# A change to a kernel

A Trainium2 kernel in raw Bass. Each change is traced through the code before it is run; then its result is given, and at the end why.

## The inputs

From the reference program:

~~~python
D_MODEL = 1024
BATCH = 1
SEQ = 512
DEPTH = 2
SWA_Q_HEADS = 8
SWA_KV_HEADS = 2
SWA_HEAD_DIM = 64
WINDOW = 128
ROT_DIM = SWA_HEAD_DIM // 4
ROPE_THETA = 500000.0
GDN_HEADS = 4
GDN_HEAD_DIM = 128
CONV_K = 4
GDN_CHUNK = 64
RET_HEADS = 4
RET_QK_DIM = 256
RET_V_DIM = 512
RET_CHUNK = 128
XPOS_THETA = 10000.0
N_GROUPS = 4
EXPERTS_PER_GROUP = 8
N_EXPERTS = N_GROUPS * EXPERTS_PER_GROUP
TOP_K = 2
D_EXPERT = 512
MOE_BLOCK = 128
EPS = 1e-6
SWA_Q_W = SWA_Q_HEADS * SWA_HEAD_DIM
SWA_KV_W = SWA_KV_HEADS * SWA_HEAD_DIM
GDN_W = GDN_HEADS * GDN_HEAD_DIM
EVEN_SPLITS = (SWA_Q_W, SWA_KV_W, SWA_KV_W, 3 * GDN_W, GDN_W, GDN_HEADS, GDN_HEADS)
EVEN_IN = SWA_Q_W + 2 * SWA_KV_W + 4 * GDN_W + 2 * GDN_HEADS
EVEN_MIX = SWA_Q_W + GDN_W
RET_QK_W = RET_HEADS * RET_QK_DIM
RET_V_W = RET_HEADS * RET_V_DIM
ODD_SPLITS = (RET_QK_W, RET_QK_W, RET_V_W, RET_V_W)
ODD_IN = 2 * RET_QK_W + 2 * RET_V_W
ODD_MIX = RET_V_W
kernel_name = 'hybrid_swa_gdn_retention_hmoe'
def setup_inputs(seed: int = 0) -> dict:
    key = jax.random.key(seed)
    ks = jax.random.split(key, 24)
    f32 = jnp.float32
    n_even = (DEPTH + 1) // 2
    n_odd = DEPTH // 2
    def normal(k, shape, scale):
        return jax.random.normal(k, shape, f32) * scale
    def gain(k, shape):
        return 1.0 + 0.02 * jax.random.normal(k, shape, f32)
    dt = jnp.exp(jax.random.uniform(ks[5], (n_even, GDN_HEADS), f32, np.log(1e-3), np.log(1e-1)))
    return {
        'x': normal(ks[0], (BATCH, SEQ, D_MODEL), 1.0),
        'ln_mix_even': gain(ks[1], (n_even, D_MODEL)),
        'w_in_even': normal(ks[2], (n_even, D_MODEL, EVEN_IN), D_MODEL ** -0.5),
        'conv_w_even': normal(ks[3], (n_even, CONV_K, 3 * GDN_W), CONV_K ** -0.5),
        'a_log_even': jnp.log(jax.random.uniform(ks[4], (n_even, GDN_HEADS), f32, 1.0, 16.0)),
        'dt_bias_even': dt + jnp.log(-jnp.expm1(-dt)),
        'q_gain_even': gain(ks[6], (n_even, SWA_HEAD_DIM)),
        'k_gain_even': gain(ks[7], (n_even, SWA_HEAD_DIM)),
        'sinks_even': normal(ks[8], (n_even, SWA_Q_HEADS), 1.0),
        'gdn_gain_even': gain(ks[9], (n_even, GDN_HEAD_DIM)),
        'w_out_even': normal(ks[10], (n_even, EVEN_MIX, D_MODEL), EVEN_MIX ** -0.5),
        'ln_mix_odd': gain(ks[11], (n_odd, D_MODEL)),
        'w_in_odd': normal(ks[12], (n_odd, D_MODEL, ODD_IN), D_MODEL ** -0.5),
        'w_out_odd': normal(ks[13], (n_odd, ODD_MIX, D_MODEL), ODD_MIX ** -0.5),
        'ln_ffn': gain(ks[14], (DEPTH, D_MODEL)),
        'w_router_group': normal(ks[15], (DEPTH, D_MODEL, N_GROUPS), D_MODEL ** -0.5),
        'b_router_group': normal(ks[16], (DEPTH, N_GROUPS), 0.01),
        'w_router_expert': normal(ks[17], (DEPTH, D_MODEL, N_EXPERTS), D_MODEL ** -0.5),
        'b_router_expert': normal(ks[18], (DEPTH, N_EXPERTS), 0.01),
        'w_gate': normal(ks[19], (DEPTH, N_EXPERTS, D_MODEL, D_EXPERT), D_MODEL ** -0.5),
        'w_up': normal(ks[20], (DEPTH, N_EXPERTS, D_MODEL, D_EXPERT), D_MODEL ** -0.5),
        'w_down': normal(ks[21], (DEPTH, N_EXPERTS, D_EXPERT, D_MODEL), D_EXPERT ** -0.5),
    }
def setup_inputs(seed=0):
    import zlib
    import numpy as np
    out = dict(_drawn_inputs(seed))
    spreads = {}
    factors = {'k_gain_even': 2.751}
    for name, (base, spread) in spreads.items():
        noise = np.random.default_rng([zlib.crc32(name.encode()), seed]).standard_normal(out[name].shape)
        drawn = base * np.exp(spread * noise) if base else spread * noise
        out[name] = jnp.asarray(drawn.astype(out[name].dtype))
    for name, factor in factors.items():
        out[name] = (out[name] * factor).astype(out[name].dtype)
    return out
~~~

## The kernel

This version passes the check below. Parts that the changes do not touch are left out, as marked.

~~~python
from contextlib import ExitStack
import numpy as np
import concourse.bass as bass
from concourse import mybir
F32 = mybir.dt.float32
F32R = mybir.dt.float32r
I32 = mybir.dt.int32
ALU = mybir.AluOpType
ACT = mybir.ActivationFunctionType
AX = mybir.AxisListType.X
P = 128
D = 1024
# ... lines 13 to 70 left out
def program(nc, x, ln_mix_even, w_in_even, conv_w_even, a_log_even, dt_bias_even, q_gain_even, k_gain_even,
# ... lines 72 to 79 left out
    with ctx:
# ... lines 81 to 229 left out
        def norm_pool(pool, ph, step, tiles=range(NT)):
# ... lines 231 to 367 left out
            pe.wait_ge(sg("a_proj_out"), 8)
            for n in range(5):
                gproj_pe(pe, n)
            pe.wait_ge(sg("a_rope"), 1)
            pe.wait_ge(sg("d_conv_ready"), 1)
            for t in range(NT):
                b = PB[2 + t % 2]
                if t >= 2:
                    pe.wait_ge(sg("a_qt_out"), t - 1)
                for j in range(4):
                    pe.transpose(b[:, j * P:(j + 1) * P], QKv[:, t, j * P:(j + 1) * P], ident)
                pe.transpose(PB[6][:, t * P:(t + 1) * P], QKv[:, t, 512:640], ident).then_inc(sg("a_qt"), 1)
            for t in range(NT):
                if t == 0:
                    pe.wait_ge(sg("a_qt_out"), NT + 1)
                    pe.wait_ge(*g_stage("g_left"))
                lo = max(t - 1, 0) * P
                n = (t + 1) * P - lo
                if t:
                    pe.wait_ge(sg("a_masked"), 4 * t)
                for g in range(2):
                    for j in range(4):
                        h = 4 * g + j
                        mm = pe.matmul(PB[h // 2][:, (h % 2) * 256 + 256 - n:(h % 2) * 256 + 256], qT[64 * g:64 * g + 64, j, t * P:(t + 1) * P],
                                       kT[64 * g:64 * g + 64, lo:lo + n], start=True, stop=True)
                        if h % 2:
                            mm.then_inc(sg("a_scores"), 1)
                gproj_pe(pe, 5 + 3 * t)
                gproj_pe(pe, 6 + 3 * t)
                pe.wait_ge(sg("a_exp"), AH * (t + 1))
                for hp in range(4):
                    if hp == 1 or t + hp == 0:
                        g_left_bank(pe, 6 + 3 * t if hp else 2)
                    if hp >= 2:
                        pe.wait_ge(sg("a_pt_out"), 4 * t + hp - 1)
                    for h in (2 * hp, 2 * hp + 1):
                        for b in range(0 if t else 1, 2):
                            mm = pe.transpose(PB[4 + hp % 2][:, (h % 2) * 256 + b * P:(h % 2) * 256 + (b + 1) * P], SC[:, h, b * P:(b + 1) * P], ident)
                    mm.then_inc(sg("a_pt"), 1)
                for h in range(AH):
                    pe.wait_ge(sg("a_pt_out"), 4 * t + h // 2 + 1)
                    if t and h == 0:
                        pe.wait_ge(sg("a_y"), t)
                    for b in range(0 if t else 1, 2):
                        mm = pe.matmul(PB[6][:, h * 64:(h + 1) * 64], PT[:, h, b * P:(b + 1) * P],
                                       A1[:, t - 1 + b, 640 + 64 * (h // 4):704 + 64 * (h // 4)], start=(b == (0 if t else 1)), stop=(b == 1))
                mm.then_inc(sg("a_pv"), 1)
                gproj_pe(pe, 7 + 3 * t)
        def attn_act(act, step):
            for n in range(8):
                t = n % 4
                act.wait_ge(sg("a_proj"), n + 1)
                if n < 4:
                    act.copy(A1[:, t, 512:776], PB[4 + n % 4][:, 0:264]).then_inc(sg("a_proj_out"), 1)
                else:
                    act.copy(A1[:, t, 0:512].rearrange("p (j g d) -> p g j d", j=4, g=2),
                             PB[4 + n % 4][:, :].rearrange("p (g j d) -> p g j d", g=2, j=4)).then_inc(sg("a_proj_out"), 1)
                if n == 3:
                    for i in range(4):
                        split_gdn_act(act, i)
                    act.wait_ge(params_in, PARAMS)
                    act.wait_ge(*g_stage("g_pre"))
                    act.activation(g_e, g_abs, ACT.Exp, scale=-1.0)
                    act.activation(ea[:, 0:4], alog_b, ACT.Exp)
                    act.activation(beta.rearrange("p (t h) -> p t h", t=NT), A1[:, :, 772:776], ACT.Exp, scale=-1.0).then_inc(sg("g_by_act"), 1)
                    act.wait_ge(*g_stage("g_one"))
                    act.activation(g_sp, g_e, ACT.Ln).then_inc(sg("g_by_act"), 1)
            act.wait_ge(sg("a_proj_out"), 8)
            act.activation(sq_tmp, QKv, ACT.Square).then_inc(sg("a_sq"), 1)
            for n in range(5):
                gproj_act(act, n)
            for t in range(NT):
                act.wait_ge(sg("a_qt"), t + 1)
                act.copy(qT[:, :, t * P:(t + 1) * P], PB[2 + t % 2][:, :].rearrange("p (j q) -> p j q", j=4)).then_inc(sg("a_qt_out"), 1)
            act.copy(kT, PB[6][:, :]).then_inc(sg("a_qt_out"), 1)
            for n in range(3):
                gsilu_act(act, n)
            for t in range(NT):
                act.wait_ge(sg("a_max"), t + 1)
                w = slice(0, 256) if t else slice(P, 256)
                for h in range(AH):
                    act.activation(SC[:, h, w], SC[:, h, w], ACT.Exp, bias=a_nmax[:, h:h + 1], accum_out=a_sum[:, h:h + 1]).then_inc(sg("a_exp"), 1)
                act.activation(a_sink, a_sink, ACT.Exp).then_inc(sg("a_sinkexp"), 1)
                gsilu_act(act, 4 + 3 * t)
                gproj_act(act, 5 + 3 * t)
                gproj_act(act, 6 + 3 * t)
                gsilu_act(act, 5 + 3 * t)
                for hp in range(4):
                    act.wait_ge(sg("a_pt"), 4 * t + hp + 1)
                    o = PT[:, 2 * hp:2 * hp + 2, w]
                    act.copy(o, PB[4 + hp % 2][:, :].rearrange("p (h n) -> p h n", h=2)[:, :, w]).then_inc(sg("a_pt_out"), 1)
                gsilu_act(act, 6 + 3 * t)
                gproj_act(act, 7 + 3 * t)
        def attn_pool(pool, step):
            pool.wait_ge(sg("a_sums"), 1)
            step.then(pool.tensor_scalar(a_rs, a_ss, 1.0 / ADH, EPS, ALU.mult, ALU.add))
            pool.tensor_tensor(a_rs, a_rs, mhalf[:, 0:40], ALU.pow).then_inc(sg("a_rstd"), 1)
        def attn_dve(dve, step):
            dve.wait_ge(params_in, PARAMS)
            dve.wait_ge(sg("a_proj_out"), 4)
            gv = lambda a: a.rearrange("p (t h) -> p t h", t=NT)
            bh = lambda a: a[:, None, :].to_broadcast([P, NT, 4])
            step.then(dve.tensor_tensor(gv(g_raw), A1[:, :, 768:772], bh(dtb_b), ALU.add))
            step.then(dve.tensor_scalar(g_val, g_raw, -1.0, None, ALU.mult))
            dve.tensor_tensor(g_abs, g_val, g_raw, ALU.max).then_inc(sg("g_by_dve"), 1)
            step.then(dve.tensor_scalar(g_raw, g_raw, 0.0, None, ALU.max))
            dve.wait_ge(*g_stage("g_exp"))
            dve.tensor_scalar(g_e, g_e, 1.0, None, ALU.add).then_inc(sg("g_by_dve"), 1)
            step.then(dve.tensor_scalar(beta, beta, 1.0, None, ALU.add))
            step.then(dve.reciprocal(beta, beta))
            dve.wait_ge(*g_stage("g_ln"))
            step.then(dve.tensor_tensor(g_raw, g_raw, g_sp, ALU.add))
            dve.scalar_tensor_tensor(gv(g_val), gv(g_raw), -1.0, bh(ea[:, 0:4]), ALU.mult, ALU.mult).then_inc(sg("g_by_dve"), 1)
            dve.wait_ge(sg("d_cw"), 1)
            dve.tensor_copy(cw, PB[2][:, 0:48]).then_inc(sg("d_conv_ready"), 1)
            dve.wait_ge(sg("d_conv_ready"), 1)
            dve.wait_ge(sg("a_proj"), 8)
            dve.memset(xc[:, :, 0:3], 0.0).then_inc(sg("d_conv_ready"), 1)
            dve.wait_ge(sg("a_sq"), 1)
            dve.tensor_reduce(a_ss.rearrange("p (t h) -> p t h", t=NT), sq_tmp.rearrange("p t (h d) -> p t h d", d=ADH), AX, ALU.add).then_inc(sg("a_sums"), 1)
            dve.wait_ge(sg("a_rstd"), 1)
            dve.wait_ge(sg("a_proj_out"), 8)
            for t in range(NT):
                v = QKv[:, t, :].rearrange("p (h d) -> p h d", d=ADH)
                step(dve.tensor_tensor(v, v, a_rs[:, t * 10:(t + 1) * 10, None].to_broadcast([P, AQK, ADH]), ALU.mult))
            step.wait()
            step.then(dve.tensor_tensor(QKv, QKv, qk_gain[:, None, :].to_broadcast([P, NT, 640]), ALU.mult))
            x1 = [QKv[:, t, :].rearrange("p (h d) -> p h d", d=ADH)[:, :, 0:8] for t in range(NT)]
            x2 = [QKv[:, t, :].rearrange("p (h d) -> p h d", d=ADH)[:, :, 8:16] for t in range(NT)]
            rot = [[rt[:, a, t * 80:(t + 1) * 80].rearrange("p (h d) -> p h d", d=8) for t in range(NT)] for a in range(4)]
            for t in range(NT):
                cs = const("rcos")[:, None, t * 8:(t + 1) * 8].to_broadcast([P, AQK, 8])
                sn = const("rsin")[:, None, t * 8:(t + 1) * 8].to_broadcast([P, AQK, 8])
                step(dve.tensor_tensor(rot[0][t], x1[t], cs, ALU.mult))
                step(dve.tensor_tensor(rot[1][t], x2[t], sn, ALU.mult))
                step(dve.tensor_tensor(rot[2][t], x2[t], cs, ALU.mult))
                step(dve.tensor_tensor(rot[3][t], x1[t], sn, ALU.mult))
            step.wait()
            for t in range(NT):
                step(dve.tensor_tensor(x1[t], rot[0][t], rot[1][t], ALU.subtract))
                step(dve.tensor_tensor(x2[t], rot[2][t], rot[3][t], ALU.add))
            step.wait()
            dve.tensor_copy(rt[:, 0, 0:1], rt[:, 0, 0:1]).then_inc(sg("a_rope"), 1)
            dve.wait_ge(sg("g_cum"), 1)
            step(dve.tensor_copy(G_col, PB[0][:, 0:16]))
            step(dve.tensor_copy(GL_col, PB[1][:, 0:16]))
            step.wait()
            dve.tensor_tensor(GL_col, GL_col, G_col, ALU.subtract).then_inc(sg("g_by_dve"), 1)
            for n in range(3):
                gconv_dve(dve, n, step)
            for t in range(NT):
                w = slice(0, 256) if t else slice(P, 256)
                n = 256 if t else P
                for b in range(4):
                    dve.wait_ge(sg("a_scores"), 4 * t + b + 1)
                    dve.scalar_tensor_tensor(SC[:, 2 * b:2 * b + 2, w], PB[b][:, :].rearrange("p (h n) -> p h n", h=2)[:, :, w], ADH ** -0.5,
                                             const("window")[:, None, w].to_broadcast([P, 2, n]), ALU.mult, ALU.add).then_inc(sg("a_masked"), 1)
                dve.wait_ge(sg("a_masked"), 4 * (t + 1))
                step.then(dve.tensor_reduce(a_max, SC[:, :, w], AX, ALU.max))
                step.then(dve.tensor_tensor(a_max, a_max, sink_b, ALU.max))
# ... lines 528 to 535 stand in the diff
                step.then(dve.reciprocal(a_rec, a_rec))
# ... lines 537 to 542 stand in the diff
        xc = r_(3 * 515).rearrange("p (s n) -> p s n", s=3)
        zs_at = lambda h: XN[:, :, 512 + h * GD:512 + (h + 1) * GD]
        def g_bank(n):
            return PB[(7, 5, 4, 7, 5)[n] if n < 5 else (7, 5, 7)[(n - 5) % 3]]
        def g_left_bank(eng, n):
            eng.wait_ge(*((sg("d_zs"), n // 4 + 1) if n % 4 == 3 else (sg("d_x"), 3 * (n // 4) + n % 4 + 1)))
        def gproj_pe(pe, n):
            if n >= 4 * GH:
                return
            h, s = n // 4, n % 4
            w = [a.rearrange("p (k s n) -> p k s n", k=KT, s=4)[:, :, s, :] for a in (WU0, ring_r[:, gdn_at[h] % RING, :])]
            pe.wait_ge(sg("e_lower"), E_GDN + n + 1)
            if n >= 3:
                g_left_bank(pe, max(m for m in range(n) if g_bank(m) is g_bank(n)))
            for k in range(KT):
                mm = split_mm(pe, g_bank(n)[:, :], [a[:, k, :] for a in w], (HTU0[:, k, :], HT_r[:, k, :]), k == 0, k == KT - 1)
            mm.then_inc(sg("d_z" if s == 3 else "d_proj"), 1)
        def gproj_act(act, n):
            if n >= 4 * GH:
                return
            h, s = n // 4, n % 4
            if s < 3:
                act.wait_ge(sg("d_proj"), 3 * h + s + 1)
                if n == 0:
                    act.wait_ge(sg("d_conv_ready"), 2)
                if h:
                    act.wait_ge(sg("d_conv"), 3 * (h - 1) + s + 1)
                act.copy(xc[:, s, 3:515], g_bank(n)[:, :]).then_inc(sg("d_x"), 1)
            else:
                act.wait_ge(sg("d_z"), h + 1)
                act.activation(zs_at(h), t4(g_bank(n)[:, :]), ACT.Silu).then_inc(sg("d_zs"), 1)
            split_gdn_act(act, n + 4)
        def gsilu_act(act, n):
            if n >= 4 * GH:
                return
            h, s = n // 4, n % 4
            if s < 3:
                act.wait_ge(sg("d_conv"), 3 * h + s + 1)
                act.activation(CV[h][:, s, :], CV[h][:, s, :], ACT.Silu).then_inc(sg("d_silu"), 1)
        def gconv_dve(dve, n, step):
            h, s = n // 4, n % 4
            if s == 3 or n >= 4 * GH:
                return
            o = CV[h][:, s, :]
            dve.wait_ge(sg("d_x"), 3 * h + s + 1)
            tap = lambda i: cw[:, i * 12 + 4 * s + h:i * 12 + 4 * s + h + 1]
            step.then(dve.tensor_scalar(o, xc[:, s, 0:512], tap(0), None, ALU.mult))
            for i in (1, 2):
                step.then(dve.scalar_tensor_tensor(o, xc[:, s, i:i + 512], tap(i), o, ALU.mult, ALU.add))
            dve.scalar_tensor_tensor(o, xc[:, s, 3:515], tap(3), o, ALU.mult, ALU.add).then_inc(sg("d_conv"), 1)
        s_.n = mixed
        hb_ = Carve(HT[:, :, :].rearrange("p k n -> p (k n)"), KT * SEQ)
        heads = []
        for u in range(2):
            def b512(u=u):
                return t4((hb_ if u and hb_.n + 512 <= hb_.size else s_)(512))
            w = dict(N1=b512(), nwT=b512(), e_dec=b512(), e_decT=b512(), eGB=b512(), Tm=b512(), TTm=b512(), Cm=b512(),
                     qd=b512(), kbg=b512(), kd=b512(), vb=b512(), og=b512(), VN=s_(128), St=s_(128),
                     n_ss=small(16), n_rs=small(16), o_ss=small(4), o_rs=small(4), bank=[PB[4 * u + i] for i in range(4)])
            heads.append(type("Head", (), w))
        pairs = [(2 * g, 2 * g + 1) for g in range(GH // 2)]
        def gb_bank(h):
            return heads[h % 2].bank[h // 2]
        def nth(h, n=0, of=1):
            return 2 * of * (h // 2) + 2 * n + h % 2 + 1
        def set_free(eng, h):
            if h < 2:
                eng.wait_ge(sg("a_y"), NT)
                eng.wait_ge(sg("d_z"), GH)
            else:
                eng.wait_ge(sg("d_v"), nth(h - 2, 2 * NT - 1, 2 * NT))
                eng.wait_ge(sg("d_o"), nth(h - 2, 2 * NT - 1, 2 * NT))
                eng.wait_ge(sg("d_oss"), nth(h - 2))
        def squares_at(h):
            H = heads[h % 2]
            return (H.N1, H.nwT) if h < 2 else (H.og, H.kd)
        def norm_col(h, s, t):
            return 8 * (h // 2) + 4 * s + t
        def gdn_norms_pe(pe):
            for h in range(GH):
# ... lines 623 to 1817 left out
~~~

## The check

Each version is built for the chip and then run in the instruction-level simulator with its race detector on. The run must end, and the outputs must be finite and agree with the reference within bounds. A version can fail by a data race, a semaphore race, a deadlock, NaN or inf, wrong values, a read of memory that it has not written, or a refusal by the build. The simulator fills memory that was never written with NaN and refuses most reads of bytes that still belong to an earlier tile.

## Change 1, to the kernel above

~~~diff
--- before.py
+++ after.py
@@ -528,8 +528,6 @@
                 step(dve.tensor_tensor(a_sink, sink_b, a_max, ALU.subtract))
                 step.wait()
                 dve.tensor_scalar(a_nmax, a_max, -1.0, None, ALU.mult).then_inc(sg("a_max"), 1)
-                for n in range(3):
-                    gconv_dve(dve, 4 + 3 * t + n, step)
                 dve.wait_ge(sg("a_exp"), AH * (t + 1))
                 dve.wait_ge(sg("a_sinkexp"), t + 1)
                 step.then(dve.tensor_tensor(a_rec, a_sum, a_sink, ALU.add))
@@ -537,6 +535,8 @@
                 dve.wait_ge(sg("a_pv"), t + 1)
                 dve.tensor_tensor(XN[:, t, 0:512].rearrange("p (h d) -> p h d", h=AH), PB[6][:, :].rearrange("p (h d) -> p h d", h=AH),
                                   a_rec[:, :, None].to_broadcast([P, AH, ADH]), ALU.mult).then_inc(sg("a_y"), 1)
+                for n in range(0, 3):
+                    gconv_dve(dve, 4 + 3 * t + n, step)
         t4 = lambda a: a.rearrange("p (t n) -> p t n", t=NT)
         r_ = Carve(ring[:, 0:2, :].rearrange("p a n -> p (a n)"), 2 * SLOT)
         CV = [r_(3 * 512).rearrange("p (s n) -> p s n", s=3) for _ in range(GH)]
~~~

### Trace

1. Hunk 1 removes the three `gconv_dve(dve, 4 + 3 * t + n, step)` calls from their place after the `a_max` increment in the VectorE tile loop. Hunk 2 puts the same calls after the `a_y` increment. Touched: `xc`, `cw`, `CV`, semaphores `d_x` (waited on) and `d_conv` (incremented), and their position against `a_exp`, `a_sinkexp`, `a_pv`, `a_y`. No shape, bank or index changes.

2. Sizes: `a_ss` has 40 columns with 10 per tile, so NT = 4; GH = 4, so `4 * GH` = 16. For index n, h = n // 4, s = n % 4. `gconv_dve` returns at once for s == 3 or n >= 16; otherwise it waits `d_x` >= 3h+s+1 and adds 1 to `d_conv`.

3. VectorE calls by trip. The prologue `for n in range(3)` brings `d_conv` to 3. t=0: n = 4, 5, 6, waiting `d_x` >= 4, 5, 6, bringing `d_conv` to 4, 5, 6. t=1: n = 7 (skipped), 8, 9, `d_conv` to 7, 8. t=2: n = 10, 11 (skipped), 12, to 9, 10. t=3: n = 13, 14, 15 (skipped), to 11, 12. The total of 12 equals 3 x GH and the increment order is unchanged; only the timing moves.

4. New VectorE order at t=0: `a_max` increment; wait `a_exp` >= 8; wait `a_sinkexp` >= 1; `a_rec`; `dve.wait_ge(sg("a_pv"), t + 1)`; the `XN` write with `a_y`; then convolution 4. So `d_conv` = 4 now comes after `a_pv` >= 1. The only printed increment of `d_conv` is the last line of `gconv_dve`.

5. ScalarE order at t=0: wait `a_max` >= 1; eight Exp activations (`a_exp` = 8); the sink Exp (`a_sinkexp` = 1); then `gsilu_act(act, 4 + 3 * t)` with n = 4, h = 1, s = 0, which is `act.wait_ge(sg("d_conv"), 3 * h + s + 1)`, that is `d_conv` >= 4. The `PT` copies that increment `a_pt_out` stand after this wait in the same stream, inside `for hp in range(4)`.

6. TensorE order at t=0: score matmuls; `gproj_pe(pe, 5)`, `gproj_pe(pe, 6)`; wait `a_exp` >= 8; then the hp loop. At hp = 0, `t + hp == 0` gives `g_left_bank(pe, 2)`: `d_x` >= 3, met in the prologue. At hp = 1, `g_left_bank(pe, 6)`: 6 % 4 = 2, so `d_x` >= 3*1+2+1 = 6. Further on, the PV loop waits `a_pt_out` >= `4 * t + h // 2 + 1`, starting at 1, and only its last matmul does `then_inc(sg("a_pv"), 1)`.

7. Can `a_pv` reach 1 while `d_conv` is 3? `d_x` stands at 4 after the prologue (`gproj_act` for n = 0, 1, 2, 4; n = 3 is the z path). Values 5 and 6 come from `gproj_act(act, 5)` and `gproj_act(act, 6)`, both issued after the wait for `d_conv` >= 4. TensorE therefore stops at hp = 1 on `d_x` >= 6. Independently, the PV matmuls need `a_pt_out` >= 1, whose increments also lie behind that ScalarE wait. The answer is no on both paths.

8. The cycle: VectorE waits `a_pv` >= 1; TensorE waits `d_x` >= 6 before it can reach the `a_pv` increment; ScalarE waits `d_conv` >= 4 before the copies that raise `d_x`; VectorE raises `d_conv` to 4 only after its `a_pv` wait. Each link is a wait ahead of an increment in one engine's own stream, so no schedule escapes it.

9. Why did the old order not close this loop? There convolution 4 followed the `a_max` increment and needed `d_x` >= 4, met in the prologue. It released `gsilu_act(act, 4)`; `gproj_act` 5 and 6 needed `d_conv` >= 2 and 3, already met; `d_x` reached 6, and VectorE came to `a_pv` only afterwards. The counts of step 3 agree with the constants of that order.

10. Does a race come before the stall? With the block gone, the `a_nmax` write is followed by the waits on `a_exp` and `a_sinkexp`, then `a_rec = a_sum + a_sink`. Both inputs are ScalarE outputs covered by those two waits. The removed `d_x` waits guarded `xc` reads, and they moved with the calls. The moved calls never start, so their accesses to `xc` and `CV[1]` do not occur. Line 527 is `step.then`, and the helper `step` is left out of the printed code.

11. Weighing: everything up to the `a_pv` wait at t=0 runs as before, with its waits intact. The three-engine cycle of step 8 is certain on every schedule and is met in the first trip. Trips 1 to 3 are never reached. The expected result is a deadlock.

Verdict before the run: it deadlocks (chance of passing: 1 in 100).

### Result

The version deadlocked.

~~~text
DeadlockException: Deadlock detected!
simulate(): machine quiescent with 65 timeline(s) still parked — deadlock:
  core 0 I-2360: parked on SemWait { wait: SyncWait { sync_type: semaphore, id: 221, ant_name: Some("a_pv"), wait_mode: sem_ge_imm, wait_value: Some(1), wait_reg: None }, receive_overhead_ns: 7 }
  core 0 I-446: parked on SemWait { wait: SyncWait { sync_type: semaphore, id: 141, ant_name: Some("e_upper"), wait_mode: sem_ge_imm, wait_value: Some(15), wait_reg: None }, receive_overhead_ns: 35 }
[cut]
~~~

## Trying a fix

Step 8 of the trace found this fault: the message has VectorE (I-2360) parked on `a_pv` >= 1. The repair must issue the calls behind `gsilu_act` 4 + 3t and 5 + 3t before that wait; the third call can stay after `a_y`, since `gsilu_act(act, 6 + 3 * t)` follows the `PT` copies.

~~~diff
--- before.py
+++ after.py
@@ -533,8 +533,10 @@
                 step.then(dve.tensor_tensor(a_rec, a_sum, a_sink, ALU.add))
                 step.then(dve.reciprocal(a_rec, a_rec))
+                for n in range(2):
+                    gconv_dve(dve, 4 + 3 * t + n, step)
                 dve.wait_ge(sg("a_pv"), t + 1)
                 dve.tensor_tensor(XN[:, t, 0:512].rearrange("p (h d) -> p h d", h=AH), PB[6][:, :].rearrange("p (h d) -> p h d", h=AH),
                                   a_rec[:, :, None].to_broadcast([P, AH, ADH]), ALU.mult).then_inc(sg("a_y"), 1)
-                for n in range(0, 3):
+                for n in range(2, 3):
                     gconv_dve(dve, 4 + 3 * t + n, step)
         t4 = lambda a: a.rearrange("p (t n) -> p t n", t=NT)
~~~

At t=0 convolutions 4 and 5 need only `a_exp`, `a_sinkexp` and `d_x` up to 5, so ScalarE reaches the `PT` copies and `a_pv` follows. Later trips ask of `gproj_act` at most `d_conv` 4 to 9, each raised in an earlier trip. The order and the total of 12 stay. The late third call meets `d_x` that `g_left_bank` already required. The remaining risk is an unprinted consumer or a `step` rule; it looks small. Chance of passing: 93 in 100.

The patched version passed the check.

The run confirms that the cycle is gone; the patched version was not run on a chip. The patch cures the fault. It gives up part of the change: six of the nine convolutions in the tile loop stand before the `a_pv` wait again, though behind the `a_exp` wait; 6, 9 and 12 stay after `a_y`. The first try's "must issue the calls" is too strong: moving `gsilu_act` 4 + 3t and 5 + 3t behind the `PT` copies would also open the cycle.

## Why change 1 failed

The rule comes from the code: an increment issued behind a wait in one stream cannot precede it. In the original kernel, convolution 4 stood ahead of the wait that the change made it cross, and its own `d_x` wait was already met. A chip would hang too (not run): the Trainium skill's "Debugging Trainium Hangs" lists unsatisfiable semaphore waits as a cause of hangs.

The trace in hindsight. Steps 7 and 8 decided it, and they hold: the message confirms the `a_pv` link. TensorE's stop at hp = 1 is not shown in the printed part of the message; it assumes that the `e_lower` waits in `gproj_pe` are met, and their increments are left out. The patched version, which leaves those waits alone, ran to the end. Step 2 inferred NT = 4 and GH = 4 from printed constants, since the definitions are left out. Step 10 depended on the unprinted helper `step`; the run reported a deadlock and no race before it, which settles that doubt for the simulator.

To carry over. When a block that increments a semaphore is moved behind a wait in a raw Bass engine stream, list every waiter on that semaphore, and check whether the increments standing behind those waiters feed the wait that was crossed.
